# A change to a kernel

A Trainium2 kernel in raw Bass. Each change is traced through the code before it is run; then its result is given, and at the end why.

## The inputs

From the reference program:

~~~python
D_MODEL = 1024
BATCH = 1
SEQ = 256
DEPTH = 2
CTX_LEN = 256
GRID_W = 64
N_MOD = 9
D_FF = 2816
FFN_RES = 0.5
POOL_WIDTH = 256
POOL_WINDOWS = (2, 4, 8, 16)
POOL_GROUP = POOL_WIDTH // 4
DN_HEADS = 4
DN_DK = 64
DN_DV = 64
DN_CONV = 5
DN_CHUNK = 64
DN_QK = DN_HEADS * DN_DK
DN_VW = DN_HEADS * DN_DV
DN_CONV_CH = 2 * DN_QK + DN_VW
ATT_HEADS = 8
ATT_KV = 2
ATT_GROUP = ATT_HEADS // ATT_KV
ATT_HD = 64
ATT_BLOCK = 128
ROPE_BASE = 10000.0
N_BRANCH = 3
MIX_WIDTH = POOL_WIDTH + DN_VW + ATT_HEADS * ATT_HD
IN_SPLITS = (POOL_WIDTH, DN_CONV_CH, DN_VW, 4 * DN_HEADS,
             ATT_HEADS * ATT_HD, ATT_KV * ATT_HD, ATT_KV * ATT_HD, N_BRANCH * D_MODEL)
IN_COLS = POOL_WIDTH + DN_CONV_CH + DN_VW + 4 * DN_HEADS + ATT_HEADS * ATT_HD + 2 * ATT_KV * ATT_HD + N_BRANCH * D_MODEL
kernel_name = "hybrid_pool_deltanet_gqa_prefix_dit"
F32 = jnp.float32
_drawn_inputs = setup_inputs
def setup_inputs(seed: int = 0) -> dict:
    key = jax.random.key(seed)
    ks = iter(jax.random.split(key, 40))
    D = D_MODEL
    nrm = lambda shape, scale: jax.random.normal(next(ks), shape, F32) * scale
    gain = lambda shape: 1.0 + nrm(shape, 0.02)
    a_log = jnp.log(jax.random.uniform(next(ks), (DEPTH, 2, DN_HEADS), F32, 1.0, 16.0))
    dt = jnp.exp(jax.random.uniform(next(ks), (DEPTH, 2, DN_HEADS), F32, np.log(1e-3), np.log(1e-1)))
    dt_bias = dt + jnp.log(-jnp.expm1(-dt))
    w_branch = jnp.concatenate([nrm((DEPTH, POOL_WIDTH, D), POOL_WIDTH ** -0.5),
                                nrm((DEPTH, DN_VW, D), DN_VW ** -0.5),
                                nrm((DEPTH, ATT_HEADS * ATT_HD, D), (ATT_HEADS * ATT_HD) ** -0.5)], axis=1)
    return {
        "x": nrm((BATCH, SEQ, D), 1.0),
        "c": nrm((BATCH, D), 1.0),
        "ctx": nrm((BATCH, CTX_LEN, D), 1.0),
        "c_ctx": nrm((D,), 1.0),
        "w_ada": nrm((DEPTH, D, N_MOD * D), 0.5 * D ** -0.5),
        "b_ada": nrm((DEPTH, N_MOD * D), 0.02),
        "norm_ffn1": gain((DEPTH, D)),
        "w_ffn1_in": nrm((DEPTH, D, 2 * D_FF), D ** -0.5),
        "w_ffn1_out": nrm((DEPTH, D_FF, D), D_FF ** -0.5),
        "norm_mix": gain((DEPTH, D)),
        "w_in": nrm((DEPTH, D, IN_COLS), D ** -0.5),
        "pool_w": nrm((DEPTH, 4, POOL_GROUP, POOL_GROUP), POOL_GROUP ** -0.5),
        "pool_scale": gain((DEPTH, POOL_WIDTH)),
        "dn_conv": nrm((DEPTH, DN_CONV, DN_CONV_CH), DN_CONV ** -0.5),
        "dn_a_log": a_log,
        "dn_dt_bias": dt_bias,
        "dn_norm": gain((DEPTH, DN_DV)),
        "q_norm": gain((DEPTH, ATT_HD)),
        "k_norm": gain((DEPTH, ATT_HD)),
        "w_branch": w_branch,
        "w_out": nrm((DEPTH, D, D), D ** -0.5),
        "norm_ffn2": gain((DEPTH, D)),
        "w_ffn2_in": nrm((DEPTH, D, 2 * D_FF), D ** -0.5),
        "w_ffn2_out": nrm((DEPTH, D_FF, D), D_FF ** -0.5),
        "norm_final": gain((D,)),
    }
def setup_inputs(seed=0):
    import zlib
    import numpy as np
    out = dict(_drawn_inputs(seed))
    spreads = {}
    factors = {'norm_ffn1': 8.0,
     'norm_mix': 8.0,
     'pool_scale': 8.0,
     'dn_norm': 8.0,
     'q_norm': 8.0,
     'k_norm': 8.0,
     'norm_ffn2': 8.0,
     'norm_final': 2.794}
    for name, (base, spread) in spreads.items():
        noise = np.random.default_rng([zlib.crc32(name.encode()), seed]).standard_normal(out[name].shape)
        drawn = base * np.exp(spread * noise) if base else spread * noise
        out[name] = __import__('jax').numpy.asarray(drawn.astype(out[name].dtype))
    for name, factor in factors.items():
        out[name] = (out[name] * factor).astype(out[name].dtype)
    return out
~~~

## The kernel

This version passes the check below. Parts that the changes do not touch are left out, as marked.

~~~python
from contextlib import ExitStack
import numpy as np
import concourse.bass as bass
from concourse import mybir
F32 = mybir.dt.float32
F32R = mybir.dt.float32r
ACT = mybir.ActivationFunctionType
ALU = mybir.AluOpType
AXX = mybir.AxisListType.X
P = 128
D = 1024
KD = D // P
LAT, CTX = 256, 256
TOK = LAT + CTX
TT = TOK // P
DEPTH = 2
FF = 2816
KF = FF // P
# ... lines 19 to 21 left out
HD = 64
# ... lines 23 to 28 left out
CHUNKS = ((0, 6), (6, 12), (12, 17), (17, 22))
# ... lines 30 to 32 left out
FFN_BASE = (0, N_FFN + N_MIX, 2 * N_FFN + N_MIX, 3 * N_FFN + 2 * N_MIX)
MIX_BASE = (N_FFN, 3 * N_FFN + N_MIX)
# ... lines 35 to 42 left out
assert 2 * sum(ADA_ROUNDS) == ADA_REST
V_ADA, V_N1, V_NM, V_N2, V_PS, V_CONV, V_DN, V_QN, V_KN = 0, 72, 80, 88, 96, 98, 128, 129, 130
N_VEC = 131
LEVELS = (2, 4, 8, 16, 32, 64)
# ... lines 47 to 65 stand in the diff
    return SUM_POINTS + NORM_POINTS + i
def head_point(l, n):
    return pool_point(l, POOL_POINTS[l]) + n
def delta_point(l, w, i):
    return head_point(l, NAT[l]) + w * DELTA_POINTS + i
# ... lines 71 to 78 left out
def build_program(nc, a):
    with ExitStack() as ctx:
        def sb(name, shape, dt=F32, at=ctx):
            return at.enter_context(nc.sbuf_tensor(name, shape, dt))
        def sem(name):
            return ctx.enter_context(nc.semaphore(name))
        class Signal:
            def __init__(self, name, *per_layer):
                self.sem = sem(name)
                self.before = [sum(per_layer[:i]) for i in range(len(per_layer))]
            def at(self, layer, n):
                return self.before[layer] + n
# ... lines 91 to 99 left out
        ada = sb("ada", [P, 2, KD * P])
# ... lines 101 to 109 left out
        ones = sb("ones", [P, P])
# ... lines 111 to 130 left out
        def mask_min(d):
            return masks[:, C_MIN - N_KEEP + d * P:C_MIN - N_KEEP + (d + 1) * P]
# ... lines 133 to 136 left out
        with ExitStack() as s:
            a_hi = sb("a_hi", [P, KF, TOK], F32R, at=s)
            a_lo = sb("a_lo", [P, KF, TOK], F32R, at=s)
# ... lines 140 to 142 left out
        qkvT = sb("qkvT", [P, 6, TOK], at=mixer)
# ... lines 144 to 148 left out
        pool_nat = sb("pool_nat", [P, TT, 2 * P], at=s)
        pool_mats = sb("pool_mats", [P, 2, 4, LAT], at=s)
        pooled = sb("pooled", [P, 2, 2, LAT], at=s)
        prob = sb("prob", [P, 2, TOK], at=s)
        probT = sb("probT", [P, 2, TOK], at=s)
# ... lines 154 to 178 stand in the diff
        gdt = sb("gdt", [P, TT, 8], at=s)
        g_abs = sb("g_abs", [P, TT, 8], at=s)
        g_log = sb("g_log", [P, TT, 8], at=s)
        neg_a = sb("neg_a", [P, 8], at=s)
# ... lines 183 to 195 stand in the diff
        mod_ps = ps[:, 7, 0:2 * DEPTH * ADA].rearrange("p (t s) -> p t s", s=2)
        s_const = sem("const_loaded")
# ... lines 198 to 212 left out
        s_lo = sem("w_lo_ready")
        s_pe = sem("blocks_done")
# ... lines 215 to 220 left out
        s_gst = [sem(f"gate_sums_stored{i}") for i in range(2)]
# ... lines 222 to 260 left out
        pl4 = Signal("pool_out", 2, 1)
# ... lines 262 to 268 left out
        ate = Signal("attention_taken", *NAT)
# ... lines 270 to 280 left out
        rowd = Signal("g_rows_read", 8, 8)
# ... lines 282 to 290 stand in the diff
        tr0 = Signal("t_first_ready", 4, 4)
# ... lines 292 to 311 left out
        yhi = Signal("y_hi_ready", KD, KD)
        ylo = Signal("y_lo_ready", KD, KD)
        gev = Signal("gate_sums_taken", N_GATE, N_GATE)
        sgm = Signal("gates_ready", KD, KD)
        mg = Signal("merged", KD, KD)
# ... lines 317 to 319 left out
        block = ctx.enter_context(nc.Block())
# ... lines 321 to 330 left out
        def root_cols(l, i):
            if i >= 9:
                return 2 * n_lat(l) * (i - 9)
            return 2 * TT * i if i < 5 else 2 * TT * 5 + 2 * n_lat(l) * (i - 5)
        def n_lat(l):
            return (TT, LAT // P)[l]
        def spread_bank(i):
# ... lines 338 to 343 stand in the diff
            return ((1, 3, 3), (4, 5, 5))[l][which]
        @block.sync
        def _(sp):
# ... lines 347 to 350 left out
            def load(j, b, src, cols=KD * P, wait=True):
                if wait:
                    sp.wait_ge(s_pe, b - RING + 1)
                sp.dma_start(raw[:, j, 0:cols], src).then_inc(s_raw[j], 16)
            def ffn(f):
                b0 = FFN_BASE[f]
                def up(it, wait=True):
                    for j in range(4):
                        load(j, b0 + 4 * it + j, a["w_up"][f, 4 * it + j], wait=wait)
# ... lines 360 to 366 left out
            def mix(l):
                b0, no = MIX_BASE[l], (TOK, LAT)[l]
                def store(g):
                    sp.wait_ge(gev.sem, gev.at(l, g + 1))
                    sp.dma_start(gate_sums[l, g, :, 0:no], ada[:, g % 2, 0:no]).then_inc(s_gst[g % 2], 16)
                def gates(i):
                    for j in range(2):
                        sp.wait_ge(s_gst[j], 16 * (N_GATE // 2 * l + (3 * i + 4 - j) // 2))
                    if i >= 4:
                        sp.wait_ge(mg.sem, mg.at(l, i - 3))
                    sp.dma_start(gate_in[:, i % 4, :, 0:no],
                                 gate_sums[l, 3 * i:3 * i + 3, :, 0:no].rearrange("g p n -> p g n")
                                 ).then_inc(s_gld[i % 4], 16)
# ... lines 380 to 413 left out
        def _(pool):
# ... lines 415 to 418 left out
            def link(ins):
                chain[0] += 1
                ins.then_inc(s_pool, 1)
                pool.wait_ge(s_pool, chain[0])
# ... lines 423 to 442 left out
            def load_ada(r, wait=True):
                for j in range(2):
                    if wait:
                        pool.wait_ge(s_adu, 4 * r + 2 * j - 2)
                    pool.dma_start(ada[:, j, :], a["w_ada_t"][ADA_FIRST - KD + 2 * r + j]).then_inc(s_ada[j], 16)
            def mixer_pool(l):
                for w in range(2):
# ... lines 450 to 453 left out
                    for d in range(2):
                        same = um[:, 8 * d:8 * d + 8, :].rearrange("p q (i c) -> p q i c", c=2)[:, :, :, d]
                        last = pool.tensor_copy(
                            same, ident.rearrange("p (o i c) -> p o i c", o=1, c=2)[:, :, :, d]
                            .to_broadcast([P, 8, P // 2]))
                    last.then_inc(uid.sem, 1)
# ... lines 460 to 462 left out
                    for d in range(2):
                        for e in range(2):
                            h = 2 * w + e
                            last = pool.tensor_tensor(
                                ke[:, 8 * d + e:8 * d + 8:2, :], k_nat[:, :, h * HD:(h + 1) * HD],
                                g_exp[:, d, :, h:h + 1].to_broadcast([P, TT, HD]), ALU.mult)
                    last.then_inc(keg.sem, 1)
                    for t in range(4):
                        n = 4 * w + t
                        if t >= 2:
# ... lines 473 to 479 stand in the diff
                                kd[:, t % 2, 2 * d:2 * d + 2, :],
                                k_nat[:, tt, 2 * w * HD:(2 * w + 2) * HD].rearrange("p (e n) -> p e n", e=2),
                                g_end[:, d, tt, 2 * w:2 * w + 2].rearrange("p (e o) -> p e o", o=1)
                                .to_broadcast([P, 2, HD]), ALU.mult)
                        last.then_inc(kds.sem, 1)
# ... lines 485 to 506 left out
        def _(act):
            chain = [0]
            def link(ins):
                chain[0] += 1
                ins.then_inc(s_act, 1)
                act.wait_ge(s_act, chain[0])
# ... lines 513 to 603 left out
            def mixer_act(l):
                b0, no = MIX_BASE[l], (TOK, LAT)[l]
                act.wait_ge(s_mixw, 16 * (l + 1))
                act.activation(ba_hi[:, :], ba_raw[:, :], ACT.Copy).then_inc(bah.sem, 1)
                def take(n):
                    act.wait_ge(s_pe, b0 + n + 1)
                    bank = ps[:, n % 2, :]
# ... lines 611 to 627 left out
                def take_tokens(n):
# ... lines 629 to 631 left out
                    act.activation(dst, ps[:, n - 5, 0:tok].rearrange("p (t n) -> p t n", n=P),
                                   ACT.Copy).then_inc(tke.sem, 1)
                def block(n):
                    landed(n % RING, b0 + n - n % RING)
                    cast(n % RING).then_inc(s_hi, 1)
                def norm_in(i):
                    if i < 5:
                        return (qkvT[:, i, :] if i < 4 else kT[:, :]), TOK
                    return (y[:, i - 1, 0:no] if i < 9 else oT[:, i - 9, 0:no]), no
                def square(i, first):
                    src, n = norm_in(i)
                    if i - first >= 2:
# ... lines 644 to 650 stand in the diff
                    if plain:
# ... lines 652 to 664 stand in the diff
                    if 1 <= n < N_PROJ:
                        take(n - 1)
                    if 11 <= n < 14:
                        take_tokens(n - 4)
                    if 0 <= n - 3 < 6:
                        j = n - 3
                        act.wait_ge(cnv.sem, cnv.at(l, j + 1))
                        act.activation(qkvT[:, j, :], conv[:, j % 2, :], ACT.Silu).then_inc(qkv.sem, 1)
# ... lines 673 to 689 left out
                act.activation(neg_a[:, :], ba_rows[:, 8:16], ACT.Exp).then_inc(naa.sem, 1)
# ... lines 691 to 696 left out
                for s in range(no // LAT):
                    act.wait_ge(pl1.sem, pl1.at(l, s + 1))
                    act.activation(pooled[:, s, :, :], ps[:, 4, :].rearrange("p (t n) -> p t n", t=2),
                                   ACT.Copy).then_inc(pl2.sem, 1)
                    gates(pool_point(l, 2 * s))
                    act.wait_ge(pl3.sem, pl3.at(l, s + 1))
                    for t in range(2):
                        last = act.activation(y[:, t, s * LAT:(s + 1) * LAT], ps[:, 5, t * LAT:(t + 1) * LAT],
                                              ACT.Copy, scale=vecs[:, l, V_PS + t:V_PS + t + 1])
                    last.then_inc(pl4.sem, 1)
                    gates(pool_point(l, 2 * s + 1))
                N = NAT[l]
                for n in range(N + 1):
# ... lines 710 to 715 left out
                    if n >= 1:
# ... lines 717 to 720 left out
                        act.activation(probT[:, (n - 1) % 2, keys], ps[:, 2 + (n - 1) % 2, keys],
# ... lines 722 to 727 stand in the diff
                    act.activation(dst[:, :, (j % 2) * P:(j % 2 + 1) * P],
# ... lines 729 to 755 stand in the diff
                            act.wait_ge(trp.sem, trp.at(l, n + 1))
                            new = slice(b * (1 - d), b * (2 - d))
                            for m in range(2):
# ... lines 759 to 761 left out
                                last = act.activation(u[:, :, :, new], v[:, :, :, new], ACT.Copy)
                            last.then_inc(upd.sem, 1)
                    for d in range(2):
                        act.wait_ge(wps.sem, wps.at(l, 2 * w + d + 1))
                        act.activation(wT[:, d, :, :], ps[:, 2 + d, :].rearrange("p (t n) -> p t n", t=TT),
# ... lines 767 to 782 stand in the diff
                    act.activation(g, g, ACT.Sigmoid).then_inc(sgm.sem, 1)
                gate(0)
                for i in range(KD):
                    block(BRANCH_BLOCK + i + 3)
                    if i + 1 < KD:
                        gate(i + 1)
                    act.wait_ge(mg.sem, mg.at(l, i + 1))
                    act.activation(a_hi[:, i, 0:no], buf_b[:, 0, 0:no], ACT.Copy).then_inc(mhi.sem, 1)
# ... lines 791 to 806 left out
        def _(vec):
            chain = [0]
            def link(ins):
                chain[0] += 1
                ins.then_inc(s_vec, 1)
                vec.wait_ge(s_vec, chain[0])
            def modulations(l, g0, g1):
                vec.wait_ge(s_const, 48)
                t0, t1 = g0 * KD, g1 * KD
# ... lines 816 to 964 left out
            def mixer_vec(l):
# ... lines 966 to 985 left out
                def gates(p):
                    for g in gates_finished(l, p - 1):
                        lower((g + 3) % RING, b0 + GATE_BLOCK + g + 3)
# ... lines 989 to 1014 left out
                def inverse_roots(part):
                    vec.wait_ge(hrt.sem, hrt.at(l, part + 1))
                    end = root_cols(l, (8, 10)[part]) + 2 * n_lat(l)
# ... lines 1018 to 1040 left out
                vec.scalar_tensor_tensor(gdt[:, :, :], gdt[:, :, :], -1.0,
                                         neg_a[:, :].rearrange("p (o n) -> p o n", o=1).to_broadcast([P, TT, 8]),
                                         ALU.mult, ALU.mult).then_inc(gdy.sem, 1)
                for i in range(POOL_POINTS[l]):
                    gates(pool_point(l, i))
                N = NAT[l]
                def maximum(n):
# ... lines 1048 to 1050 left out
                    vec.tensor_scalar(stat[:, n % 2, 1:2], stat[:, n % 2, 0:1], -(HD ** -0.5), None,
                                      ALU.mult).then_inc(nmx.sem, 1)
# ... lines 1053 to 1056 left out
                for n in range(N + 2):
                    if 1 <= n <= N:
# ... lines 1059 to 1062 left out
                        vec.tensor_scalar(prob[:, m % 2, keys], prob[:, m % 2, keys], stat[:, m % 2, 3:4], None,
                                          ALU.mult).then_inc(prb.sem, 1)
                    if n < N:
                        maximum(n)
                    if n >= 2:
                        m = n - 2
                        rows, t, cols = head_of(m)
                        vec.wait_ge(att.sem, att.at(l, m + 1))
                        vec.tensor_copy(y[rows, 4 + t, cols], ps[rows, 4 + m % 2, 0:P]).then_inc(ate.sem, 1)
# ... lines 1072 to 1075 left out
                vec.wait_ge(gcp.sem, gcp.at(l, 1))
# ... lines 1077 to 1111 stand in the diff
                        qk = ps[:, 0:2, cols].rearrange("p e (t n) -> p t e n", t=2)
                        q0 = 8 * d + 4 * (i % 2)
                        for q in range(4):
                            bcol = d * 4 + 2 * w + q % 2
                            last = vec.scalar_tensor_tensor(
# ... lines 1117 to 1119 left out
                        vec.tensor_tensor(
                            qkm[:, q0:q0 + 4, :].rearrange("p (t e) n -> p t e n", e=2), qk,
                            em[:, i % 2, :, :].rearrange("p (t e) n -> p t e n", e=2), ALU.mult).then_inc(edn.sem, 1)
                        if i % 2:
                            u, off = first_column(um[:, 8 * d:8 * d + 8, :], d), (P, 8, P // 2)
                            link(vec.tensor_tensor(
                                u, first_column(amT[:, 8 * d:8 * d + 8, :], d),
                                first_column(mask_one(d).rearrange("p (o n) -> p o n", o=1), d).to_broadcast(off),
                                ALU.mult))
                            vec.wait_ge(uid.sem, uid.at(l, w + 1))
                            vec.tensor_tensor(
                                u, u, first_column(ident.rearrange("p (o n) -> p o n", o=1), d).to_broadcast(off),
# ... lines 1132 to 1138 stand in the diff
                            n = 2 * NL * w + 2 * i + d
                            vec.wait_ge(xps.sem, xps.at(l, n + 1))
                            vec.tensor_tensor(
                                xm[:, 8 * d:8 * d + 8, :], ps[:, d, :].rearrange("p (q n) -> p q n", q=8),
                                mask_level(i, d).rearrange("p (o n) -> p o n", o=1).to_broadcast([P, 8, 64]),
                                ALU.mult).then_inc(xmk.sem, 1)
                        for d in range(2):
                            n = 2 * NL * w + 2 * i + d
                            vec.wait_ge(yps.sem, yps.at(l, n + 1))
                            vec.wait_ge(tr0e.sem, tr0e.at(l, 2 * w + d + 1))
                            old = slice(b * d, b * (d + 1))
# ... lines 1150 to 1155 stand in the diff
                        vec.tensor_tensor(
                            ub[:, 8 * d:8 * d + 8, :].rearrange("p (t e) n -> p t e n", e=2),
                            ps[:, d, :].rearrange("p (t e n) -> p t e n", t=TT, e=2),
                            bt.rearrange("p t (e o) -> p t e o", o=1).to_broadcast([P, TT, 2, HD]),
                            ALU.mult).then_inc(ube.sem, 1)
                    if w:
                        vec.wait_ge(st.sem, st.at(l, 5))
                    vec.memset(state[:, :, :], 0.0).then_inc(st.sem, 1)
                    for t in range(4):
                        n = 4 * w + t
                        vec.wait_ge(ws.sem, ws.at(l, n + 1))
                        for d in range(2):
                            tt = scan_tile(d, t)
# ... lines 1169 to 1173 left out
                        vec.engine_nop().then_inc(s_vec, 1)
                        vec.wait_ge(s_vec, chain[0])
                        for d in range(2):
                            tt = scan_tile(d, t)
                            last = vec.tensor_tensor(vnew[:, d, :, :], ub[:, 8 * d + 2 * tt:8 * d + 2 * tt + 2, :],
# ... lines 1179 to 1189 stand in the diff
                        vec.tensor_tensor(state[:, :, :], state[:, :, :],
                                          ps[:, 1, 0:2 * HD].rearrange("p (d n) -> p d n", d=2),
                                          ALU.add).then_inc(st.sem, 1)
                        for d in range(2):
                            tt = scan_tile(d, t)
                            dst = oT[:, w, tt * P:(tt + 1) * P]
                            src = ps[:, 5, d * P:(d + 1) * P]
                            if t % 2 == 0:
                                last = vec.tensor_copy(dst, src)
                            else:
                                last = vec.tensor_tensor(dst, dst, src, ALU.add)
                        if t % 2 == 0:
                            link(last)
                            vec.engine_nop().then_inc(oe.sem, 1)
                        else:
# ... lines 1205 to 1224 stand in the diff
                    vec.wait_ge(sgm.sem, sgm.at(l, i + 1))
                    g, b = gate_in[:, i % 4, :, 0:no], 3 * (i % 2)
                    link(vec.tensor_tensor(g, g, ps[:, b:b + 3, 0:no], ALU.mult))
                    link(vec.tensor_tensor(rms[:, 0:no], g[:, 0], g[:, 1], ALU.add))
                    vec.tensor_tensor(buf_b[:, 0, 0:no], rms[:, 0:no], g[:, 2], ALU.add).then_inc(mg.sem, 1)
                    lower((i + 3) % RING, bm + i + 3)
                    vec.wait_ge(mhi.sem, mhi.at(l, i + 1))
                    vec.tensor_tensor(a_lo[:, i, 0:no], buf_b[:, 0, 0:no], a_hi[:, i, 0:no].bitcast(F32),
                                      ALU.subtract).then_inc(mlo.sem, 1)
                bo = bm + KD
                for i in range(KD):
                    vec.wait_ge(s_pe, bo + i + 1)
# ... lines 1237 to 1263 left out
        def _(pe):
            def ada_tile(t, w):
                for k in range(KD):
                    last = pe.matmul(mod_ps[:, t, :], w[:, k * P:(k + 1) * P], c_act[:, k, :],
# ... lines 1268 to 1275 left out
            def norm(s, n):
# ... lines 1277 to 1281 left out
                for t in range(n // P):
                    cols = slice(t * P, (t + 1) * P)
# ... lines 1284 to 1293 left out
            def products(out, rows_hi, rows_lo, j, k, i, n, first, last):
                wh, wl = w_hi[:, j % RING, k * P:(k + 1) * P], w_lo[:, j % RING, k * P:(k + 1) * P]
                pe.matmul(out, wh, rows_hi[:, i, 0:n], start=first, stop=False)
                pe.matmul(out, wh, rows_lo[:, i, 0:n], start=False, stop=False)
                return pe.matmul(out, wl, rows_hi[:, i, 0:n], start=False, stop=last)
# ... lines 1299 to 1339 left out
            def mixer_pe(l):
                b0, no = MIX_BASE[l], (TOK, LAT)[l]
                first_two(MIX_STAGE[l], b0, TOK)
                def head_sum(i, n, bank):
                    pe.wait_ge(hsq.sem, hsq.at(l, i + 1))
                    for t in range(n // P):
                        c = root_cols(l, i) + 2 * t
                        ins = pe.matmul(ps[:, bank, c:c + 2], buf_a[:, i % 2, t * P:(t + 1) * P],
                                        head_ones[:, 0:P:HD], start=True, stop=True)
                    ins.then_inc(hsum.sem, 1)
# ... lines 1350 to 1371 left out
                def gates(p):
                    plan = gate_plan(l)
                    for c in range(plan[p], plan[p + 1]):
                        g, k = divmod(c, KD)
                        b = b0 + GATE_BLOCK + g
                        if k == 0:
                            pe.wait_ge(s_lo, b + 1)
                            if g >= 2:
                                pe.wait_ge(gev.sem, gev.at(l, g - 1))
                            else:
                                pe.wait_ge(bae.sem, bae.at(l, 1))
                        ins = products(ps[:, 6 + g % 2, 0:no], h_hi, h_lo, g, k, k, no, k == 0, k == KD - 1)
                        if k == KD - 1:
                            ins.then_inc(s_pe, 1)
# ... lines 1386 to 1436 left out
                N = NAT[l]
# ... lines 1438 to 1441 left out
                def scores(n):
                    rows, t, cols = head_of(n)
# ... lines 1444 to 1448 left out
                def turn_probs(n):
                    k0 = 0 if n < 16 else 2
# ... lines 1451 to 1456 left out
                def weigh(n):
                    rows, _, _ = head_of(n)
                    k0 = 0 if n < 16 else 2
                    pe.wait_ge(pte.sem, pte.at(l, n + 1))
                    if n >= 2:
                        pe.wait_ge(ate.sem, ate.at(l, n - 1))
                    else:
                        pe.wait_ge(pl4.sem, pl4.at(l, no // LAT))
# ... lines 1465 to 1478 left out
                pe.wait_ge(ate.sem, ate.at(l, N))
                for j in range(4):
# ... lines 1481 to 1483 left out
                    for t in range(TT):
                        ins = pe.transpose(ps[:, j % 2, t * P:(t + 1) * P], src[:, t * P:(t + 1) * P], ident)
                    ins.then_inc(ntp.sem, 1)
                pe.wait_ge(gdy.sem, gdy.at(l, 1))
# ... lines 1488 to 1500 stand in the diff
                            col = 4 * d + 2 * w + q % 2
                            ins = pe.matmul(ps[:, 2 + i % 2, q * P:(q + 1) * P],
                                            gdt[:, t0 + q // 2, col:col + 1].to_broadcast([P, P]), tri(d),
                                            start=True, stop=True)
# ... lines 1505 to 1510 stand in the diff
                                pe.matmul(ps[:, 4 + q % 2, cols], qkvT[r, 2 + w, cols], qkvT[r, 2 + w, cols],
                                          start=True, stop=True)
                                ins = pe.matmul(ps[:, q % 2, cols], qkvT[r, 2 + w, cols], qkvT[r, w, cols],
# ... lines 1514 to 1518 left out
                    pe.wait_ge(rowd.sem, rowd.at(l, 4 * w + 4))
# ... lines 1520 to 1570 left out
                    for t in range(4):
# ... lines 1572 to 1583 left out
                        for d in range(2):
                            tt = scan_tile(d, t)
# ... lines 1586 to 1599 left out
                        gates(delta_point(l, w, PREP_POINTS + 2 + 2 * t))
# ... lines 1601 to 1624 stand in the diff
                    if i >= 2:
                        pe.wait_ge(outd.sem, outd.at(l, i - 1))
                    dense(i, bo + i, 7 * (i % 2), no, a_hi, a_lo).then_inc(s_pe, 1)
# ... lines 1628 to 1640 left out
def constants():
# ... lines 1642 to 1669 left out
    for g, w in enumerate(WINDOWS):
        lo, hi = np.clip(t - w // 2, 0, LAT), np.clip(t + w - w // 2, 0, LAT)
# ... lines 1672 to 1693 left out
    proj, bas, gate, merge, outs, vec, pw, rows = [], [], [], [], [], [], [], []
# ... lines 1695 to 1707 left out
        cols = [chan(v["b_ada"][l][None])[:, 0], chan(v["norm_ffn1"][l][None])[:, 0],
                chan(v["norm_mix"][l][None])[:, 0], chan(v["norm_ffn2"][l][None])[:, 0],
                chan(v["pool_scale"][l][None])[:, 0],
                chan(v["dn_conv"][l]).transpose(0, 2, 1).reshape(P, 6 * TAPS)]
# ... lines 1712 to 1733 left out
~~~

## The check

Each version is built for the chip and then run in the instruction-level simulator with its race detector on. The run must end, and the outputs must be finite and agree with the reference within bounds. A version can fail by a data race, a semaphore race, a deadlock, NaN or inf, wrong values, a read of memory that it has not written, or a refusal by the build. The simulator fills memory that was never written with NaN and refuses most reads of bytes that still belong to an earlier tile. The race detector takes semaphore waits and drains, with what follows from them, as order. Queue order serves between TensorE's matmuls and transposes, except in the row-tile case below; on another engine it does not order a compute instruction's write after an earlier compute instruction's read, whatever the distance. It also counts as data races, when nothing orders them, two engines on one PSUM bank and 32-partition quadrant, reads included; two matmuls from different row tiles of one tiling mode into one bank and quadrant; and two Pool instructions in which different Q7 cores both read or both write the same 16 partitions, the cores being counted from each operand's start partition. A wait on an engine's compute instruction covers its earlier compute instructions. Most reads of SBUF or PSUM bytes last written under another tensor's name are refused, padding included.

## Change 1, to the kernel above

~~~diff
--- before.py
+++ after.py
@@ -47,19 +47,23 @@
 NAT = (4 * QH, 2 * QH)
 N_GATE = 3 * KD
 GATE_BLOCK, BRANCH_BLOCK = N_PROJ, N_PROJ + N_GATE
-SUM_POINTS, NORM_POINTS, LAST_POINTS = 3, 9, 3
+SUM_POINTS, NORM_POINTS, LAST_POINTS = 3, 9, 2
+LAST_UNITS = (4, 6)
+Y_ORDER = (0, 1, 4, 5, 6, 7, 2, 3)
+Y_EARLY = 6
 POOL_POINTS = (4, 2)
 PREP_POINTS, SCAN_POINTS = 8, 8
 DELTA_POINTS = PREP_POINTS + 1 + SCAN_POINTS
 NORM_ORDER = (4, 5, 6, 7, 8, 0, 1, 2, 3)
 def gate_plan(l):
     units = [KD] * SUM_POINTS + [2] * NORM_POINTS + [2] * POOL_POINTS[l] + [(1, 2)[l]] * NAT[l]
-    units += 2 * ([2] * PREP_POINTS + [7] + [3] * SCAN_POINTS)
-    rest = N_GATE * KD - sum(units)
-    units += [rest * (i + 1) // LAST_POINTS - rest * i // LAST_POINTS for i in range(LAST_POINTS)]
+    rest = N_GATE * KD - sum(units) - sum(LAST_UNITS) - 2 * (2 * PREP_POINTS + 3 * SCAN_POINTS)
+    for w in range(2):
+        units += [2] * PREP_POINTS + [rest * (w + 1) // 2 - rest * w // 2] + [3] * SCAN_POINTS
+    units += LAST_UNITS
     return [sum(units[:i]) for i in range(len(units) + 1)]
 def gates_finished(l, p):
-    if p < 0:
+    if p < 0 or p + 1 >= len(gate_plan(l)):
         return range(0)
     return range(gate_plan(l)[p] // KD, gate_plan(l)[p + 1] // KD)
 def pool_point(l, i):
@@ -154,25 +158,20 @@
         ba_raw = sb("ba_raw", [P, KD * 16], at=s)
         ba_hi = sb("ba_hi", [P, KD * 16], F32R, at=s)
         ba_lo = sb("ba_lo", [P, KD * 16], F32R, at=s)
+        w_pool = sb("w_pool", [P, 2, HD], at=s)
         s.close()
         s = ExitStack()
         k_nat = sb("k_nat", [P, TT, 2 * P], at=s)
-        vd_nat = sb("vd_nat", [P, TT, 2 * P], at=s)
         amT = sb("amT", [P, 16, P], at=s)
         tm = sb("tm", [P, 16, P], at=s)
-        um = sb("um", [P, 16, P], at=s)
-        xm = sb("xm", [P, 16, HD], at=s)
+        qkm = sb("qkm", [P, 16, P], at=s)
+        q_dec = sb("q_dec", [P, 2, TOK], at=s)
         em = sb("em", [P, 2, 4, P], at=s)
         eg = sb("eg", [P, 2, 4, P], at=s)
-        qkm = sb("qkm", [P, 16, P], at=s)
-        q_dec = sb("q_dec", [P, 2, TOK], at=s)
         wT = sb("wT", [P, 2, TT, P], at=s)
         state = sb("state", [P, 2, HD], at=s)
         vnew = sb("vnew", [P, 2, 2, HD], at=s)
         vtmp = sb("vtmp", [P, 2, 2, HD], at=s)
-        s.close()
-        s = ExitStack()
-        above = sb("above", [P, 15976], at=s)
         ba = sb("ba", [P, TT, 16], at=s)
         ba_rows = sb("ba_rows", [P, 16], at=s)
         beta = sb("beta", [P, TT, 8], at=s)
@@ -183,13 +182,17 @@
         g_cum = sb("g_cum", [P, 2, TT, 4], at=s)
         g_exp = sb("g_exp", [P, 2, TT, 4], at=s)
         g_end = sb("g_end", [P, 2, TT, 4], at=s)
-        g_state = sb("g_state", [P, 2, TT], at=s)
-        w_pool = sb("w_pool", [P, 2, HD], at=s)
+        g_state = sb("g_state", [P, 2, 2, TT], at=s)
         stat = sb("stat", [P, 2, 4], at=s)
+        sb("pad", [P, 40], at=s)
+        um = sb("um", [P, 16, P], at=s)
+        xm = sb("xm", [P, 16, HD], at=s)
+        vd_nat = sb("vd_nat", [P, TT, 2 * P], at=s)
         y = sb("y", [P, KD, TOK], at=s)
         s.close()
         oT = qkvT[:, 4:6, :]
         ke = xm
+        eg_late = wT[:, :, :, :]
         ub = em[:, :, :, :].rearrange("p a q (b n) -> p (a q b) n", b=2)
         kd = eg[:, :, :, :].rearrange("p a q n -> p a (q n)")[:, :, 0:4 * HD].rearrange("p a (q n) -> p a q n", q=4)
         ps = ctx.enter_context(nc.psum_tensor("ps", [P, 8, 512], F32))
@@ -282,9 +285,10 @@
         ega = Signal("eg_ready", 8, 8)
         eax = Signal("e_ready", 8, 8)
         edn = Signal("e_used", 8, 8)
+        qdd = Signal("q_decayed", 8, 8)
         gram = Signal("grams_ready", 4, 4)
-        gend = Signal("g_end_ready", 2, 2)
-        gendx = Signal("g_end_exp", 2, 2)
+        gend = Signal("g_end_ready", 1, 1)
+        gendx = Signal("g_end_exp", 1, 1)
         uid = Signal("u_identity_ready", 2, 2)
         u1 = Signal("u_first_ready", 4, 4)
         NL = len(LEVELS)
@@ -338,6 +342,8 @@
             return (0, 1, 4, 5)[i % 4]
         def channel_rows(n):
             return (prob[:, 0, :], probT[:, 0, :], probT[:, 1, :])[n - 7]
+        def decay_rows(i):
+            return (eg, eg_late)[i // 2][:, i % 2, :, :]
         def scan_tile(d, t):
             return ((2, 3, 0, 1), (3, 2, 1, 0))[d][t]
         def mods_at(l, which):
@@ -473,7 +479,8 @@
                             pool.wait_ge(su.sem, su.at(l, n - 1))
                         elif w:
                             pool.wait_ge(su.sem, su.at(l, 3 + t))
-                        pool.wait_ge(gendx.sem, gendx.at(l, w + 1))
+                        pool.wait_ge(gendx.sem, gendx.at(l, 1))
+                        pool.wait_ge(qdd.sem, qdd.at(l, 4 * w + 4))
                         for d in range(2):
                             tt = scan_tile(d, t)
                             last = pool.tensor_tensor(
@@ -644,7 +651,7 @@
                         act.wait_ge(hsum.sem, hsum.at(l, i - 1))
                     act.activation(buf_a[:, i % 2, 0:n], src, ACT.Square).then_inc(hsq.sem, 1)
                 def roots(lo, hi):
-                    bank = 0 if lo else 5
+                    bank = 1 if lo else 5
                     act.wait_ge(hsum.sem, hsum.at(l, hi))
                     plain = root_cols(l, 4) if lo == 0 else 0
                     end = root_cols(l, hi - 1) + 2 * n_lat(l)
@@ -652,13 +659,18 @@
                         act.activation(rms[:, 0:plain], ps[:, bank, 0:plain], ACT.Sqrt, bias=eps_col[:, 0:1])
                     act.activation(rms[:, plain:end], ps[:, bank, plain:end], ACT.Sqrt, bias=eps_col[:, 0:1],
                                    scale=1.0 / HD).then_inc(hrt.sem, 1)
+                def gate_sum(g):
+                    act.wait_ge(s_pe, b0 + GATE_BLOCK + g + 1)
+                    if l or g >= 2:
+                        act.wait_ge(s_gst[g % 2], 16 * (N_GATE // 2 * l + g // 2))
+                    act.activation(ada[:, g % 2, 0:no], ps[:, 6 + g % 2, 0:no], ACT.Copy).then_inc(gev.sem, 1)
                 def gates(p):
                     for g in gates_finished(l, p):
-                        act.wait_ge(s_pe, b0 + GATE_BLOCK + g + 1)
-                        if l or g >= 2:
-                            act.wait_ge(s_gst[g % 2], 16 * (N_GATE // 2 * l + g // 2))
-                        act.activation(ada[:, g % 2, 0:no], ps[:, 6 + g % 2, 0:no], ACT.Copy).then_inc(gev.sem, 1)
+                        gate_sum(g)
                         block(GATE_BLOCK + g + 3)
+                def y_upper(j):
+                    k = Y_ORDER[j]
+                    act.activation(a_hi[:, KD + k, 0:no], y[:, k, 0:no], ACT.Copy).then_inc(yhi.sem, 1)
                 for n in range(N_PROJ + 3):
                     if n >= 2:
                         block(n)
@@ -722,6 +734,8 @@
                                        ACT.Copy).then_inc(pte.sem, 1)
                     if n < N:
                         gates(head_point(l, n))
+                act.wait_ge(ate.sem, ate.at(l, N))
+                act.wait_ge(pl4.sem, pl4.at(l, no // LAT))
                 for j in range(4):
                     act.wait_ge(ntp.sem, ntp.at(l, j + 1))
                     dst = (k_nat, vd_nat)[j // 2]
@@ -729,27 +743,32 @@
                                    ps[:, j % 2, :].rearrange("p (t n) -> p t n", t=TT), ACT.Copy).then_inc(nte.sem, 1)
                 act.wait_ge(gct.sem, gct.at(l, 1))
                 act.activation(g_exp[:, :, :, :], g_cum[:, :, :, :], ACT.Exp).then_inc(gex.sem, 1)
+                act.wait_ge(gend.sem, gend.at(l, 1))
+                act.activation(g_end[:, :, :, :], g_end[:, :, :, :], ACT.Exp)
+                act.activation(g_state[:, :, :, :], g_state[:, :, :, :], ACT.Exp).then_inc(gendx.sem, 1)
                 for w in range(2):
                     for i in range(4):
                         n = 4 * w + i
                         act.wait_ge(row.sem, row.at(l, n + 1))
-                        if i >= 2:
-                            act.wait_ge(edn.sem, edn.at(l, n - 1))
-                        act.activation(eg[:, i % 2, :, :], ps[:, 2 + i % 2, :].rearrange("p (q n) -> p q n", q=4),
+                        act.activation(decay_rows(i), ps[:, 2 + i % 2, :].rearrange("p (q n) -> p q n", q=4),
                                        ACT.Exp).then_inc(ega.sem, 1)
+                        gates(delta_point(l, w, 2 * i))
                         act.wait_ge(rowd.sem, rowd.at(l, n + 1))
                         act.activation(em[:, i % 2, :, :], em[:, i % 2, :, :], ACT.Exp).then_inc(eax.sem, 1)
-                        for m in range(2):
-                            gates(delta_point(l, w, 2 * i + m))
-                    act.wait_ge(gend.sem, gend.at(l, w + 1))
-                    act.activation(g_end[:, :, :, 2 * w:2 * w + 2], g_end[:, :, :, 2 * w:2 * w + 2], ACT.Exp)
-                    act.activation(g_state[:, :, :], g_state[:, :, :], ACT.Exp).then_inc(gendx.sem, 1)
-                    gates(delta_point(l, w, PREP_POINTS))
+                        gates(delta_point(l, w, 2 * i + 1))
+                    late = gates_finished(l, delta_point(l, w, PREP_POINTS))
+                    for g in late[:-1]:
+                        gate_sum(g)
+                        block(GATE_BLOCK + g + 3)
+                    for g in late[-1:]:
+                        gate_sum(g)
                     for d in range(2):
                         act.wait_ge(tr0.sem, tr0.at(l, 2 * w + d + 1))
                         act.activation(tm[:, 8 * d:8 * d + 8, :],
                                        ps[:, 2 + 2 * d:4 + 2 * d, :].rearrange("p b (q n) -> p (b q) n", q=4),
                                        ACT.Copy).then_inc(tr0e.sem, 1)
+                    for g in late[-1:]:
+                        block(GATE_BLOCK + g + 3)
                     for i, b in enumerate(LEVELS):
                         for d in range(2):
                             n = 2 * NL * w + 2 * i + d
@@ -767,16 +786,17 @@
                                        ACT.Copy).then_inc(wte.sem, 1)
                     for m in range(SCAN_POINTS):
                         gates(delta_point(l, w, PREP_POINTS + 1 + m))
+                        if w and m < Y_EARLY:
+                            y_upper(m)
                 act.wait_ge(oe.sem, oe.at(l, 8))
                 for i in range(9, 11):
                     square(i, 9)
+                gates(delta_point(l, 2, 0))
                 roots(9, 11)
-                for i in range(LAST_POINTS):
-                    gates(delta_point(l, 2, i))
+                gates(delta_point(l, 2, 1))
                 act.wait_ge(ydn.sem, ydn.at(l, 1))
-                act.wait_ge(ate.sem, ate.at(l, N))
-                for k in range(KD):
-                    act.activation(a_hi[:, KD + k, 0:no], y[:, k, 0:no], ACT.Copy).then_inc(yhi.sem, 1)
+                for j in range(Y_EARLY, KD):
+                    y_upper(j)
                 def gate(i):
                     act.wait_ge(s_gld[i % 4], 16 * (KD // 4 * l + i // 4 + 1))
                     g = gate_in[:, i % 4, :, 0:no]
@@ -1077,35 +1097,43 @@
                 vec.tensor_copy(g_cum[:, :, :, :], ps[:, 5, 0:2 * TT * 4].rearrange("p (d t h) -> p d t h", d=2, t=TT)
                                 ).then_inc(gct.sem, 1)
                 vec.wait_ge(gct.sem, gct.at(l, 1))
+                totals = ps[:, 5, 32:64].rearrange("p (d t h) -> p d t h", d=2, t=TT)
+                vec.tensor_tensor(g_end[:, :, :, :], totals, g_cum[:, :, :, :], ALU.subtract)
+                for e in range(2):
+                    r = slice(e * HD, (e + 1) * HD)
+                    last = vec.tensor_copy(g_state[r, :, :, :],
+                                           totals[r, :, :, e:4:2].rearrange("p d t w -> p w d t"))
+                last.then_inc(gend.sem, 1)
+                def decay_queries(w, i):
+                    d, cols = i // 2, slice(i % 2 * 2 * P, (i % 2 + 1) * 2 * P)
+                    for e in range(2):
+                        r = slice(e * HD, (e + 1) * HD)
+                        last = vec.tensor_tensor(
+                            q_dec[r, d, cols].rearrange("p (t n) -> p t n", t=2),
+                            qkvT[r, w, cols].rearrange("p (t n) -> p t n", t=2),
+                            decay_rows(i)[r, e:4:2, :], ALU.mult)
+                    last.then_inc(qdd.sem, 1)
+                def y_lower(j):
+                    k = Y_ORDER[j]
+                    vec.wait_ge(yhi.sem, yhi.at(l, j + 1))
+                    vec.tensor_tensor(a_lo[:, KD + k, 0:no], y[:, k, 0:no], a_hi[:, KD + k, 0:no].bitcast(F32),
+                                      ALU.subtract).then_inc(ylo.sem, 1)
                 for w in range(2):
                     if w:
                         vec.wait_ge(su.sem, su.at(l, 4))
                     for i in range(4):
                         n, d, t0 = 4 * w + i, i // 2, 2 * (i % 2)
                         rows4 = ps[:, 2 + i % 2, :].rearrange("p (q n) -> p q n", q=4)
-                        end = P - 1 if d == 0 else 0
                         vec.wait_ge(row.sem, row.at(l, n + 1))
                         vec.wait_ge(ega.sem, ega.at(l, n + 1))
                         if i >= 2:
                             vec.wait_ge(edn.sem, edn.at(l, n - 1))
                         for q in range(4):
                             g = g_cum[:, d, t0 + q // 2, 2 * w + q % 2:2 * w + q % 2 + 1]
-                            vec.scalar_tensor_tensor(em[:, i % 2, q, :], rows4[:, q, :], g, mask_min(d),
-                                                     ALU.subtract, ALU.min)
-                        last4 = rows4[:, :, end:end + 1].rearrange("p (t e) o -> p t (e o)", t=2)
-                        link(vec.tensor_tensor(g_end[:, d, t0:t0 + 2, 2 * w:2 * w + 2], last4,
-                                               g_cum[:, d, t0:t0 + 2, 2 * w:2 * w + 2], ALU.subtract))
-                        for e in range(2):
-                            r = slice(e * HD, (e + 1) * HD)
-                            link(vec.tensor_copy(g_state[r, d, t0:t0 + 2], last4[r, :, e]))
-                        vec.engine_nop().then_inc(rowd.sem, 1)
+                            last = vec.scalar_tensor_tensor(em[:, i % 2, q, :], rows4[:, q, :], g, mask_min(d),
+                                                            ALU.subtract, ALU.min)
+                        last.then_inc(rowd.sem, 1)
                         cols = slice(t0 * P, (t0 + 2) * P)
-                        for e in range(2):
-                            r = slice(e * HD, (e + 1) * HD)
-                            vec.tensor_tensor(
-                                q_dec[r, d, cols].rearrange("p (t n) -> p t n", t=2),
-                                qkvT[r, w, cols].rearrange("p (t n) -> p t n", t=2),
-                                eg[r, i % 2, e:4:2, :], ALU.mult)
                         vec.wait_ge(eax.sem, eax.at(l, n + 1))
                         vec.wait_ge(gram.sem, gram.at(l, 2 * w + 2))
                         vec.wait_ge(bact.sem, bact.at(l, 1))
@@ -1132,7 +1160,6 @@
                                 ALU.add).then_inc(u1.sem, 1)
                         for m in range(2):
                             gates(delta_point(l, w, 2 * i + m))
-                    vec.engine_nop().then_inc(gend.sem, 1)
                     gates(delta_point(l, w, PREP_POINTS))
                     for i, b in enumerate(LEVELS):
                         for d in range(2):
@@ -1150,6 +1177,8 @@
                             t = tm[:, 8 * d:8 * d + 8, :].rearrange("p q (i c) -> p q i c", c=2 * b)[:, :, :, old]
                             v = ps[:, d, :].rearrange("p (q i c) -> p q i c", q=8, c=b)
                             vec.tensor_tensor(t, t, v, ALU.subtract).then_inc(tup.sem, 1)
+                        if i < 4:
+                            decay_queries(w, i)
                     for d in range(2):
                         vec.wait_ge(ups.sem, ups.at(l, 2 * w + d + 1))
                         bt = beta[:, :, 4 * d + 2 * w:4 * d + 2 * w + 2]
@@ -1179,11 +1208,11 @@
                                                      vtmp[:, d, :, :], ALU.subtract)
                         last.then_inc(vn.sem, 1)
                         vec.wait_ge(op.sem, op.at(l, n + 1))
-                        vec.wait_ge(gendx.sem, gendx.at(l, w + 1))
+                        vec.wait_ge(gendx.sem, gendx.at(l, 1))
                         vec.wait_ge(st.sem, st.at(l, 5 * w + t + 1))
                         for d in range(2):
                             tt = scan_tile(d, t)
-                            last = vec.tensor_scalar(state[:, d, :], state[:, d, :], g_state[:, d, tt:tt + 1], None,
+                            last = vec.tensor_scalar(state[:, d, :], state[:, d, :], g_state[:, w, d, tt:tt + 1], None,
                                                      ALU.mult)
                         link(last)
                         vec.wait_ge(su.sem, su.at(l, n + 1))
@@ -1205,20 +1234,21 @@
                             last.then_inc(oe.sem, 1)
                         for m in range(2):
                             gates(delta_point(l, w, PREP_POINTS + 1 + 2 * t + m))
+                        if w:
+                            for j in ((0, 1), (2, 3), (4,), (5,))[t]:
+                                y_lower(j)
                 gates(delta_point(l, 2, 0))
                 inverse_roots(1)
+                gates(delta_point(l, 2, 1))
                 for i in range(9, 11):
                     normed(i, i)
-                for i in range(1, LAST_POINTS + 1):
-                    gates(delta_point(l, 2, i))
                 vec.wait_ge(hn.sem, hn.at(l, 11))
                 for i in range(2):
                     last = vec.tensor_tensor(y[:, 2 + i, 0:no], y[:, 2 + i, 0:no], oT[:, i, 0:no], ALU.mult)
                 last.then_inc(ydn.sem, 1)
-                for k in range(KD):
-                    vec.wait_ge(yhi.sem, yhi.at(l, k + 1))
-                    vec.tensor_tensor(a_lo[:, KD + k, 0:no], y[:, k, 0:no], a_hi[:, KD + k, 0:no].bitcast(F32),
-                                      ALU.subtract).then_inc(ylo.sem, 1)
+                gates(delta_point(l, 2, 2))
+                for j in range(Y_EARLY, KD):
+                    y_lower(j)
                 bm = b0 + BRANCH_BLOCK
                 for i in range(KD):
                     vec.wait_ge(s_pe, bm + i + 1)
@@ -1488,13 +1518,16 @@
                 for d in range(2):
                     ins = pe.matmul(ps[:, 5, d * TT * 4:(d + 1) * TT * 4], tri(d), gdt[:, :, 4 * d:4 * d + 4],
                                     start=True, stop=True)
+                for d in range(2):
+                    ins = pe.matmul(ps[:, 5, 32 + d * TT * 4:32 + (d + 1) * TT * 4], ones[:, :], gdt[:, :, 4 * d:4 * d + 4],
+                                    start=True, stop=True)
                 ins.then_inc(gcp.sem, 1)
                 pe.wait_ge(nte.sem, nte.at(l, 4))
                 pe.wait_ge(gct.sem, gct.at(l, 1))
                 for w in range(2):
                     for i in range(4):
                         n, d, t0 = 4 * w + i, i // 2, 2 * (i % 2)
-                        if i >= 2:
+                        if n >= 2:
                             pe.wait_ge(ega.sem, ega.at(l, n - 1))
                             pe.wait_ge(rowd.sem, rowd.at(l, n - 1))
                         for q in range(4):
@@ -1505,6 +1538,8 @@
                         ins.then_inc(row.sem, 1)
                         gates(delta_point(l, w, 2 * i))
                         if i < 2:
+                            if n == 0:
+                                pe.wait_ge(gend.sem, gend.at(l, 1))
                             for q in range(4):
                                 r = slice((q % 2) * HD, (q % 2 + 1) * HD)
                                 cols = slice((t0 + q // 2) * P, (t0 + q // 2 + 1) * P)
@@ -1601,24 +1636,33 @@
                     if w == 0:
                         pe.wait_ge(st.sem, st.at(l, 5))
                         pe.wait_ge(oe.sem, oe.at(l, 4))
+                bm = b0 + BRANCH_BLOCK
+                def branch(i, k0, k1):
+                    bank = 3 * (i % 2) + (0 if k0 < 2 else 1 if k0 < 4 else 2)
+                    for k in range(k0, k1):
+                        ins = products(ps[:, bank, 0:no], a_hi, a_lo, i, k, KD + k, no, k == k0, k == k1 - 1)
+                    return ins
                 gates(delta_point(l, 2, 0))
                 for i in range(9, 11):
-                    head_sum(i, no, 0)
+                    head_sum(i, no, 1)
                 gates(delta_point(l, 2, 1))
                 pe.wait_ge(hin.sem, hin.at(l, 2))
                 for i in range(9, 11):
                     spread(i, i, no)
-                gates(delta_point(l, 2, 2))
-                bm = b0 + BRANCH_BLOCK
+                pe.wait_ge(ylo.sem, ylo.at(l, Y_EARLY))
+                for i in range(2):
+                    pe.wait_ge(s_lo, bm + i + 1)
+                    branch(i, 0, 2)
+                    branch(i, 4, 8)
                 pe.wait_ge(ylo.sem, ylo.at(l, KD))
-                for i in range(KD):
-                    if i >= 2:
-                        pe.wait_ge(mg.sem, mg.at(l, i - 1))
+                for i in range(2):
+                    branch(i, 2, 4).then_inc(s_pe, 1)
+                for i in range(2, KD):
+                    pe.wait_ge(mg.sem, mg.at(l, i - 1))
                     pe.wait_ge(s_lo, bm + i + 1)
-                    for k in range(KD):
-                        bank, lo, hi = (0, 0, 1) if k < 2 else (1, 2, 3) if k < 4 else (2, 4, 7)
-                        ins = products(ps[:, 3 * (i % 2) + bank, 0:no], a_hi, a_lo, i, k, KD + k, no, k == lo, k == hi)
-                    ins.then_inc(s_pe, 1)
+                    branch(i, 0, 2)
+                    branch(i, 2, 4)
+                    branch(i, 4, 8).then_inc(s_pe, 1)
                 bo = bm + KD
                 pe.wait_ge(mlo.sem, mlo.at(l, KD))
                 for i in range(KD):
~~~

### Trace

1. The diff, hunk by hunk.
- Plan: `LAST_POINTS` 2, `LAST_UNITS`, `Y_ORDER`, `Y_EARLY`; `gate_plan` puts the rest at `PREP_POINTS`; range guard in `gates_finished`.
- SBUF: `w_pool` moves to the attention scope; the delta scope and the upper scope merge; `above` goes; `um`, `xm`, `vd_nat` move up; `g_state` gains a `w` axis; `eg_late` aliases `wT`.
- Signals: `qdd` new; `gend`, `gendx` once per layer. `decay_rows(i)` picks `eg` or `eg_late`.
- Pool: `kd` writes wait on `gendx` 1 and `qdd`.
- ACT: late roots use bank 1; `gate_sum`, `y_upper`; waits on `ate`, `pl4` before the `k_nat`/`vd_nat` copies; `g_end`/`g_state` Exp once; the `edn` wait goes; `late` gates reordered; early `y_upper`.
- DVE: `totals` in bank 5, columns 32:64; `decay_queries` inside the level loop; `rowd` on the last `em` write; early `y_lower`.
- PE: two `ones` matmuls into bank 5; `n >= 2` wait; `gend` wait; `head_sum` bank 1; `branch` split.

2. Space. Floats per partition in the merged scope: `k_nat` 1024, `amT`, `tm`, `qkm` 2048 each, `q_dec`, `em`, `eg`, `wT` 1024 each, `state` 128, `vnew` and `vtmp` 256 each, 11904 in all. `um` 2048, `xm` 1024 and `vd_nat` 1024 bring it to 16000. The small tensors and `pad` sit between, where before they sat above 15976. The net change is 24 + 40 + 8 − 128 floats, so `y` moves down slightly.

3. Do tensors live during attention overlap the attention scope? `ba` to `stat` now start near float 11904. The printed attention tensors are `pool_nat` 1024, `pool_mats` 2048, `pooled` 1024, `prob` 1024, `probT` 1024, `ba_*` 384, `w_pool` 128: 6656 floats. Lines 144 to 148 are left out, so the total and the base cannot be formed. On the printed sizes there are over 5000 floats of clearance.

4. The `k_nat` copies land on attention bytes. The PE has `pe.wait_ge(ate.sem, ate.at(l, N))` before the transposes, and ACT now waits on `ate` N and `pl4` itself. Both earlier users are finished by then.

5. Bank 5, `totals`. The PE writes columns 0:16, 16:32, 32:48, 48:64, each with `start=True`. The Trainium skill's "PSUM — Partial Sum Buffer" says such a flag clears bits and leaves data, and nothing accumulates here. `gcp` rides on the last matmul, and matmuls complete in order. DVE waits on `gcp`, copies `g_cum`, waits on `gct`, then reads `totals` with one PSUM input. The next PE write to banks 4/5 is the gram matmul, behind `pe.wait_ge(gend.sem, gend.at(l, 1))` at n = 0. The row matmuls before it use bank 2. `ones` against `gdt` gives the tile's sum, which equals the end column read before. `e:4:2` gives h = 2w + e, matching `p w d t`.

6. `g_end`, `g_state`. `gend` is on the last DVE copy and covers the subtract. ACT waits on `gend`, applies Exp once, and `gendx` covers both. Pool and DVE wait on `gendx.at(l, 1)`, values 1 and 2. Each layer increments once, as `Signal(…, 1, 1)` declares.

7. Banks 2/3 in the row loop. For n = 0..7 the PE writes bank 2 + i%2, ACT reads after `row`, DVE after `ega`, and the PE rewrites at n ≥ 2 after `ega` and `rowd` n−1. `rowd` is on the fourth `em` write, now DVE's last read of the bank. At n = 4 the waits are value 3, long met. Eight increments per layer remain.

8. `eg` (i = 0, 1) without the `edn` wait. ACT writes it at n = 0, 1, 4, 5; DVE reads it in `decay_queries(w, 0..1)`, after its own `ega` waits. Pool's `kd` aliases `eg` and now waits on `qdd.at(l, 4w+4)`: 4, then 8. Does ACT's write at n = 4 follow the `kd` reads of w = 0? ACT waits on `row` 5, which the PE issues after its w = 0 scan matmuls, and those depend on `kds`. The scan lines 1572 to 1599 are left out; matmul order carries the edge.

9. `eg_late` is `wT` under its own name, shape [P, 2, 4, P], so the name rule holds.
- Write at n = 2, 3: first use in the layer. Write at n = 6, 7: after `row` 7, 8, behind the PE's w = 0 reads of `wT`.
- Read by `decay_queries(w, 2)` and `(w, 3)` at levels 2 and 3.
- Overwrite: `act.wait_ge(wps.sem, …)` then the copy into `wT[:, d]`. Is the DVE read ordered first? d = 0 is read at level 2, d = 1 at level 3. DVE's later `xmk`/`tup` increments at levels 4 and 5 cover those reads. The `wps` matmul consumes the finished `um`, and the PE's waits stand in lines 1520 to 1570, left out. ACT's printed level loop also waits on `trp` for n up to level 5. The printed producers increment after the reads, so the chain is available.

10. `q_dec` is now written during the levels and read by the PE in the scan. The PE waits on `qdd` nowhere in print; DVE's `ube`, `st` and `vn` increments all follow `decay_queries(w, 3)`. For w = 1 the overwrite follows `vec.wait_ge(su.sem, su.at(l, 4))` and the `op` waits.

11. Gate plan. Layer 0, with QH = 8 assumed from the head count (its line is left out): 24 + 18 + 8 + 32 = 82; rest = 192 − 82 − 10 − 80 = 20, ten per w. w = 0 prep ends at 98, the rest point at 108: `late` = range(12, 13). The scan ends at 132, w = 1 prep at 148, rest at 158: `late` = range(18, 19). The scan ends at 182, then 186, 192. Layer 1: 78, rest 24; 94→106 gives `late` = (11, 12). There ACT does sum 11, block, sum 12, the `tm` copies, then block 15. The PE needs `gev` 12 for g = 13 only later. DVE's `lower` for these runs at the next `gates` call, in the scan. The `tr0e` copies wait only on `tr0`, so no cycle forms.

12. Reordered `gates(2i)` on ACT before the `rowd` wait. It needs `s_pe` from PE point 2i, issued just after `row` n+1, which needs `s_lo` of a block lowered three gates back. DVE's `gates(p)` lowers those finished at p − 1, inside an earlier trip. A gate takes four points in prep, so the lead holds.

13. Last points. PE calls indices for (2,0), (2,1); the plan has both. DVE's `gates(delta_point(l, 2, 2))` uses p − 1 = (2,1), giving g = 23, block +26 = `BRANCH_BLOCK` + 2. The PE's i = 0, 1 need blocks +24, +25, from g = 21 (176) and g = 22 (184, point (2,0)), lowered at DVE's (2,1). `s_lo` arrives before `normed`.

14. Early `y_upper`/`y_lower`. k = 0, 1 come from ACT behind its `pl4` wait, k = 4..7 from DVE behind `ate` N. They write `a_hi`/`a_lo` rows 8..15. Do those bytes overlap live delta tensors? Row 8 of `a_hi` is at float 4096, rows 12–15 at 6144–8191; `a_lo` rows sit 11264 higher. The bases rest on lines that are left out. Skipped rows 10, 11 wait for `ydn`. The reordered layout cannot be summed against them, and this stays the open risk. Counts: `yhi` 6 + 2, `ylo` 2+2+1+1+2, both 8; DVE at t = 0 needs `yhi` 2, given after ACT's scan points 0, 1, which depend on PE points of step 0.

15. Banks at the end. `head_sum` into bank 1 waits on `hsq` after `oe` 8, which follows DVE's read of `ps[:, 1]`. ACT reads bank 1, then `hin` gates `spread` into banks 1 and 4 (i%4 = 1, 2). Early branches write banks 0, 2, 3, 5; banks 1 and 4 are written after `ylo` 8, which follows `normed`. Bank 5's last read precedes `oe` 8; bank 0, 2, 3 readers precede `ylo` 6. `s_pe` counts one per i, on the last matmul.

16. No printed line yields a certain fault. Possible ones, in order: an overlap of early `a_hi`/`a_lo` writes with delta tensors, then the `wT` overwrite. The riskiest new access that print can close is `kd` over `eg`, closed by `pool.wait_ge(qdd.sem, qdd.at(l, 4 * w + 4))`. The forecast is a pass, with a race as the next likeliest outcome.

Verdict before the run: it passes the check (chance of passing: 62 in 100).

### Result

The version passed the check.

## Why change 1 passed

A near version failed with a data race:

~~~text
PsumBankConflict: PSUM bank conflict (core 0): PE WRITE(ps) and the earlier DVE READ(ps) both use PSUM bank 5, partitions 0-31, and nothing orders them: the earlier instruction is DVE instruction #738 and engine PE is only synchronized with DVE instructions through #736.
Prior Instruction I-4234 : DVE TensorCopy out=[dt.float32@g_state_set:[[16, 64], [1, 16]]] in=[dt.float32@ps_set+2592:[[4096, 64], [2, 2], [4, 8]]] 
[cut]
~~~

From that version to this one:

~~~diff
--- before.py
+++ after.py
@@ -1539,4 +1539,6 @@
                         gates(delta_point(l, w, 2 * i))
                         if i < 2:
+                            if n == 0:
+                                pe.wait_ge(gend.sem, gend.at(l, 1))
                             for q in range(4):
                                 r = slice((q % 2) * HD, (q % 2 + 1) * HD)
~~~

The change puts a second result in PSUM bank 5. The `ones` matmuls write columns 32:64 (`totals`), which DVE reads after `gct` has fired: one subtract into `g_end`, then two copies into `g_state`. The passing kernel also had the gram matmuls `pe.matmul(ps[:, 4 + q % 2, cols], ...)`. There `pe.wait_ge(gct.sem, gct.at(l, 1))` was enough, because the `g_cum` copy was DVE's last read of bank 5.

The message names the earlier access: a DVE TensorCopy into `g_state`, offset 2592 = 5 × 512 + 32, 64 partitions, so the e = 0 copy. It is DVE #738; the PE is synchronized only through #736. That fits `rowd` and `ega` being awaited only for `n >= 2`. The PE write is cut from the message; in the printed code the first PE write to bank 5 after the `gct` wait is the gram matmul at n = 0, q = 1, which covers columns 0:128 of bank 5 and so overwrites `totals` itself.

`pe.wait_ge(gend.sem, gend.at(l, 1))` closes it. `gend` rides on the last copy, and the check lets a wait on a compute instruction cover that engine's earlier compute instructions.

The rule comes from the message and the Trainium skill's "PSUM — Partial Sum Buffer": two engines on one bank and quadrant need a semaphore between them. That page reports a collision error and wrong reads on trn2; this kernel on a chip is not run.

The trace in hindsight. Step 5 decided it, naming the `gend` wait before the gram matmul on bank 5. Step 16 called `kd` over `eg` the riskiest new access that print can close, but the near version failed on bank 5.

Step 14's rows and offsets hold, with `KD + k` and KD = 8. Step 11 slips at "The PE needs `gev` 12 for g = 13 only later": on its own numbers g = 13 starts at unit 104, inside the same point 94→106. No cycle follows, because `gev` 12 comes from sum 11, which ACT takes first.

Steps 3, 8, 9, 10, 14 and 15 rested on left-out lines; step 11 assumed QH = 8. The pass settles, for the simulator only, the early `a_hi`/`a_lo` overlap, the `wT` overwrite and the gate ordering.

To carry over. When a change adds a read of a PSUM bank after the increment that used to release that bank, find the next matmul into the same bank and check that it waits on a semaphore attached to the new last reader or to a later compute instruction of that reader's engine, or that the order follows from other waits or drains.
